# A change to a kernel

A Trainium2 kernel in Tile. Each change is traced through the code before it is run; then its result is given, and at the end why.

## The inputs

From the reference program:

~~~python
D_MODEL = 1024
BATCH = 1
SEQ = 256
DEPTH = 1
CHUNK = 64
N_META = 16
BLOCK = math.gcd(N_META, CHUNK)
N_MIXERS = 2
N_LAYERS_A = (DEPTH + N_MIXERS - 1) // N_MIXERS
N_LAYERS_B = DEPTH // N_MIXERS
EPS = 1e-6
D_FF = 2816
A_HEADS = 8
A_DK = D_MODEL // 2 // A_HEADS
A_DV = D_MODEL // A_HEADS
A_CONV = 4
A_QK = A_HEADS * A_DK
A_V = A_HEADS * A_DV
A_COLS = 2 * A_QK + 2 * A_V + 2 * A_HEADS
B_HEADS = 8
B_DK = 128
B_DV = D_MODEL // B_HEADS
B_F = B_HEADS * B_DK
B_I = B_HEADS * B_DV
B_COLS = 2 * B_F + 2 * B_I
DEPTH_2 = 2
N_A_LAYERS = DEPTH_2 // 2
N_B_LAYERS = DEPTH_2 - N_A_LAYERS
NEG_INF = -1e30
GDN_QK_HEADS = 8
GDN_V_HEADS = 16
GDN_HEAD_DIM = 128
GDN_QK_DIM = GDN_QK_HEADS * GDN_HEAD_DIM
GDN_V_DIM = GDN_V_HEADS * GDN_HEAD_DIM
GDN_CONV_DIM = 2 * GDN_QK_DIM + GDN_V_DIM
GDN_IN_DIM = GDN_CONV_DIM + GDN_V_DIM + 2 * GDN_V_HEADS
GDN_CONV_WIDTH = 4
GDN_CHUNK = 64
SWA_Q_HEADS = 16
SWA_KV_HEADS = 4
SWA_GROUP = SWA_Q_HEADS // SWA_KV_HEADS
SWA_WINDOW = 128
def setup_inputs(seed=0):
    out = dict(first_inputs(seed))
    for name, value in second_inputs(seed + 1).items():
        if name != "x":
            out[name + "_2"] = value
    return out
def setup_inputs(seed=0):
    import zlib
    import numpy as np
    out = dict(_drawn_inputs(seed))
    spreads = {}
    factors = {'a_conv_b': 3.451,
     'a_norm_w_2': 4.205,
     'a_out_norm_w_2': 6.774,
     'kv_norm_w_2': 8.0,
     'b_norm_w_2': 8.0,
     'b_sinks_2': 197.091,
     'ffn_norm_w_2': 4.184,
     'ffn_conv_b_2': 4.063,
     'final_norm_w_2': 22.533,
     'rel_bias_table_2': 3.201}
    for name, (base, spread) in spreads.items():
        noise = np.random.default_rng([zlib.crc32(name.encode()), seed]).standard_normal(out[name].shape)
        drawn = base * np.exp(spread * noise) if base else spread * noise
        out[name] = jnp.asarray(drawn.astype(out[name].dtype))
    for name, factor in factors.items():
        out[name] = (out[name] * factor).astype(out[name].dtype)
    return out
~~~

## The kernel

This version passes the check below. Parts that the changes do not touch are left out, as marked.

~~~python
import math
from contextlib import ExitStack, contextmanager
import numpy as np
import concourse.bass as bass
import concourse.tile as tile
from concourse import mybir
from concourse._compat import with_exitstack
F32 = mybir.dt.float32
F32R = mybir.dt.float32r
I32 = mybir.dt.int32
AF = mybir.ActivationFunctionType
ALU = mybir.AluOpType
AX = mybir.AxisListType
PSUM = bass.MemoryType.PSUM
DRAM = bass.MemoryType.DRAM
D = 1024
KD = 8
NM = 16
SEQ = 256
TT = NM + SEQ
KF = 22
EPS = 1e-6
NEG = -1e30
G_COL = 0
AC_W = 96
AC_B = AC_W + 32
GC_W = AC_B + 8
FC_W = GC_W + 128
FC_B = FC_W + 2 * 132
WO_C = FC_B + 88
NCOL = WO_C + 1
LOOK = 3
INVERT_COST = 55.0
GD_ORDER = [(kind, m) for kind, a, b in (("k", 0, 8), ("q", 0, 4), ("z", 0, 8), ("q", 4, 8), ("z", 8, 16), ("v", 0, 16))
            for m in range(a, b)]
K_ID = 0
K_TRI = 128
K_ML = 256
NKC = 512
class Weave:
    def __init__(self, pe, dve):
        self.pe, self.fill_dve = pe, dve
        self.now = self.dve = self.block = self.pool = 0.0
        self.done, self.fillers, self.chains, self.active, self.delayed = set(), [], [], [], []
        self.free = [0.0] * 8
    def mark(self, *name):
        self.done.add(name)
    def work(self, d, after=0.0):
        self.dve = max(self.dve, self.now + after) + d
        return self.dve
    def later(self, gen, t):
        self.delayed.append([t, gen])
    def gate(self, depth):
        while self.now < self.free[-depth]:
            yield self.free[-depth]
    def step(self):
        while self.fillers:
            try:
                r = next(self.fillers[0])
            except StopIteration:
                self.fillers.pop(0)
                return True
            self.block = 1e9
            if r is None:
                self.now += self.pe
                self.work(self.fill_dve)
                return True
            if isinstance(r, float):
                self.block = r
            return False
        self.block = 1e9
        return False
    def advance(self, c, pool):
        try:
            cost, lat, d = next(c[1])
            self.now += cost
            c[0] = (self.work(d) if d else self.now) + lat
        except StopIteration:
            pool.remove(c)
    def need(self, name):
        while name not in self.done:
            ready = [c for c in self.delayed if c[0] <= self.now]
            if ready:
                self.advance(ready[0], self.delayed)
            elif not self.step():
                self.now = min([c[0] for c in self.delayed] + [self.block])
    def run(self, conc):
        while self.chains or self.active or self.delayed or self.fillers:
            for c in list(self.chains):
                if len(self.active) < conc and all(d in self.done for d in c[0]):
                    self.active.append([self.now, c[1]])
                    self.chains.remove(c)
            pick = None
            for pool in (self.delayed, self.active):
                for c in pool:
                    if pick is None and c[0] <= self.now:
                        pick = (c, pool)
            if pick is not None:
                self.advance(*pick)
            elif not self.step():
                self.now = min([c[0] for c in self.delayed + self.active] + [self.block])
@with_exitstack
def stack_kernel(ctx, tc, w, xt, cols, rows, gw, baw, rel, kc, kb, out):
    nc = tc.nc
    V, S, P_, T_ = nc.vector, nc.scalar, nc.gpsimd, nc.tensor
    const = ctx.enter_context(tc.tile_pool(name="const", bufs=1))
    wraw = ctx.enter_context(tc.tile_pool(name="wraw", bufs=4))
    wspl = ctx.enter_context(tc.tile_pool(name="wspl", bufs=5))
    act_p = ctx.enter_context(tc.tile_pool(name="act", bufs=1))
    wk = ctx.enter_context(tc.tile_pool(name="wk", bufs=2))
    sm = ctx.enter_context(tc.tile_pool(name="sm", bufs=2))
    pp = ctx.enter_context(tc.tile_pool(name="pp", bufs=1, space=PSUM))
    rot = [0]
    def ps_mm(tag=None):
        if tag is None:
            rot[0] += 1
            tag = "st" if rot[0] % 3 == 0 else "mm"
        return pp.tile([128, 512], F32, name=tag, tag=tag, bufs=2 if tag == "st" else 4)
    def ps_ax():
        return pp.tile([128, 512], F32, name="ax", tag="ax", bufs=2)
    def after(first, then):
        tc.add_manual_dep(then.ins, first.ins.name,
                          mybir.DependencyInfo(mybir.DependencyClass.NoSync, mybir.DependencyReason.DATA),
                          reason="order")
    lastw, lastmm = [None], [None]
    state = {"next": 0, "half": {}, "extra": None, "end": 0}
    NH = 2 * w.shape[0]
    whole = {}
    def in_extra(u):
        return state["extra"] is not None and u < state["end"] and u % 8 in (1, 4, 7)
    def load_half(u, raw=None):
        if raw is None:
            raw = whole.get(u)
            if raw is None:
                raw = wraw.tile([128, 1024], F32, name="raw", tag="raw")
# ... lines 136 to 140 left out
        hi = pool.tile([128, 1024], F32R, name="whi", tag="whi")
        lo = pool.tile([128, 1024], F32R, name="wlo", tag="wlo")
# ... lines 143 to 149 left out
    def more_weights(first, tiles):
        with tc.tile_pool(name="wx", bufs=3) as pool:
            state["extra"], state["end"] = pool, (first + tiles) // 8
            yield
            state["extra"] = None
    def ahead(cur, want):
        while state["next"] < NH and state["next"] <= want:
            u = state["next"]
            extra = in_extra(u)
            live = [v for v in range(cur, u) if state["half"][v][2] is (state["extra"] if extra else wspl)]
            if u > cur and len(live) >= (3 if extra else 5):
                break
            load_half(u)
            state["next"] += 1
    def wtile(base, i):
        t = base + i
        hf = t // 8
        u = hf
        for _ in range(LOOK):
            u += 1
            while u in whole:
                u += 1
        ahead(hf, u)
        hi, lo, _ = state["half"][hf]
        c = (t % 8) * 128
        return hi[:, c:c + 128], None if lo is None else lo[:, c:c + 128]
    h = act_p.tile([128, KD, TT], F32, name="h")
    xh = act_p.tile([128, KD, TT], F32R, name="xh")
    xl = act_p.tile([128, KD, TT], F32R, name="xl")
    colt = const.tile([128, NCOL], F32, name="colt")
    kct = const.tile([128, NKC], F32, name="kct")
    rowt = const.tile([128, 64], F32, name="rowt")
    nc.sync.dma_start(out=colt[:, 0:96], in_=cols[:, 0:96])
    raw0 = wraw.tile([128, 1024], F32, name="raw", tag="raw")
# ... lines 184 to 188 left out
    for u in range(1, 4):
        raws.append(wraw.tile([128, 1024], F32, name="raw", tag="raw"))
# ... lines 191 to 196 left out
    ones = const.tile([128, 128], F32, name="ones")
    V.memset(ones, 1.0)
    epsc = const.tile([128, 2], F32, name="epsc")
    V.memset(epsc[:, 0:1], EPS)
    V.memset(epsc[:, 1:2], 4.0 * EPS)
    dm0 = const.tile([128, 1], F32, name="dm0")
# ... lines 203 to 205 left out
    def consts():
        nc.sync.dma_start(out=kct[:, 128:], in_=kc[:, 128:])
        nc.sync.dma_start(out=colt[:, 96:], in_=cols[:, 96:])
    def gcol(i, k):
        return colt[:, G_COL + i * 8 + k:G_COL + i * 8 + k + 1]
    def mm3(ps, wt, x, first, last):
        hi, lo = wt
        xhh, xll = x
        T_.matmul(ps, hi, xhh, start=first, stop=False)
        T_.matmul(ps, hi, xll, start=False, stop=False)
        lastmm[0] = T_.matmul(ps, lo, xhh, start=False, stop=last)
    def proj_m(base, m, kt, rhs, T, tag=None):
        ps = ps_mm(tag)[:, :T]
        for k in range(kt):
            mm3(ps, wtile(base, m * kt + k), rhs(k), k == 0, k == kt - 1)
        return ps
# ... lines 222 to 241 left out
    def rsqrt_dve(v, n, pool):
        y = pool.tile([128, n], F32, name="rq_y")
        t = pool.tile([128, n], F32, name="rq_t")
        V.tensor_scalar(out=t.bitcast(I32), in0=v.bitcast(I32), scalar1=1, scalar2=None,
                        op0=ALU.logical_shift_right)
        V.tensor_scalar(out=y.bitcast(I32), in0=t.bitcast(I32), scalar1=-1, scalar2=0x5f3759df,
                        op0=ALU.mult, op1=ALU.add)
# ... lines 249 to 254 left out
    def warm(ps, n, dep=None):
        for _ in range(n):
            ins = T_.matmul(ps[:, 0:128], ones, ones, start=True, stop=True)
            if dep is not None:
                after(dep, ins)
    class Norm:
        def __init__(self, T, pe=False):
            self.T = T
            self.pe = [ps_ax(), ps_ax()] if pe else None
            self.acc = wk.tile([128, TT], F32, name="acc", tag="acc", bufs=2)
            self.n = 0
        def add(self, src, warm=True):
            a = self.acc[:, :self.T]
            if self.pe is not None:
                sq = wk.tile([128, TT], F32, name="sq", tag="sq", bufs=3)
# ... lines 270 to 276 left out
            else:
                sq = wk.tile([128, TT], F32, name="sq", tag="sq", bufs=3)
# ... lines 279 to 284 left out
            if self.n == 4 and warm:
                d = sm.tile([128, 1], F32, name="dmy", tag="dmy")
                S.activation(out=d, in_=a[:, 0:1], func=AF.Sqrt)
        def finish(self, half=False, act=True, fill=(0, 0)):
            T = self.T
# ... lines 290 to 293 left out
            sd = sm.tile([128, 3], F32, name="sd", tag="sd")
# ... lines 295 to 311 left out
            if act:
                S.activation(out=sd[:, :n], in_=sd[:, :n], func=AF.Sqrt)
                rt = sm.tile([128, 3], F32, name="rt", tag="rt", bufs=3)
# ... lines 315 to 324 left out
            rb = wk.tile([128, TT], F32, name="rb", tag="rb", bufs=2)
# ... lines 326 to 328 left out
    def prep(k, gi, t0):
        hk = h[:, k, t0:]
        S.activation(out=xh[:, k, t0:], in_=hk, func=AF.Identity, scale=gcol(gi, k))
        V.scalar_tensor_tensor(out=xl[:, k, t0:], in0=hk, scalar=gcol(gi, k),
                               in1=xh[:, k, t0:].bitcast(F32), op0=ALU.mult, op1=ALU.subtract)
    def prep_full(k, gi, t0, rb):
        hk = h[:, k, t0:]
        T = TT - t0
        xn = wk.tile([128, TT], F32, name="xn", tag="sq", bufs=3)
        V.scalar_tensor_tensor(out=xn[:, :T], in0=hk, scalar=gcol(gi, k), in1=rb[:, :T],
                               op0=ALU.mult, op1=ALU.mult)
        S.copy(xh[:, k, t0:], xn[:, :T])
        V.tensor_tensor(out=xl[:, k, t0:], in0=xn[:, :T], in1=xh[:, k, t0:].bitcast(F32), op=ALU.subtract)
    def rescale(gi, t0, rb):
        for k in range(KD):
            prep_full(k, gi, t0, rb)
    def xrhs(t0):
        return lambda k: (xh[:, k, t0:], xl[:, k, t0:])
    def split(dh, dl, src):
        S.copy(dh, src)
        V.tensor_tensor(out=dl, in0=src, in1=dh.bitcast(F32), op=ALU.subtract)
    def down(base, kt, rhs, T, t0, post, fin, group=0, pss=None):
        if post is None:
            def evac(m, ps):
                V.tensor_tensor(out=h[:, m, t0:], in0=ps, in1=h[:, m, t0:], op=ALU.add)
                fin(m)
# ... lines 355 to 358 left out
        with tc.tile_pool(name="yg", bufs=1) as yp:
            yg = yp.tile([128, KD, TT], F32, name="yg")
            def evac(m, ps):
                nrm.add(ps)
                S.activation(out=yg[:, m, :T], in_=ps, func=AF.Identity, scale=gcol(gi, m))
            proj(base, KD, kt, rhs, T, evac, group)
            _, rb = nrm.finish(half, fill=(3, 8))
            for m in range(KD):
                t = wk.tile([128, TT], F32, name="t1", tag="t1", bufs=2)
# ... lines 368 to 370 left out
    def ffn(base, T, t0, rb, conv, post, fin, group=4, gi=None):
        with tc.tile_pool(name="hid", bufs=1) as hp, more_weights(base, 66 * KD):
            hh = hp.tile([128, KF, T], F32R, name="hh")
            hl = hp.tile([128, KF, T], F32R, name="hl")
            pend = {}
            def evac(m, ps):
# ... lines 377 to 379 left out
                t = wk.tile([128, TT], F32, name="fu", tag=f"fu{m % 2}", bufs=3 - m % 2)[:, :T]
                if conv is None:
                    V.tensor_tensor(out=t, in0=ps, in1=rb[:, :T], op=ALU.mult)
                else:
                    c = j + KF * (m % 2)
                    wc = lambda tap: colt[:, FC_W + conv * 132 + tap * 44 + c:FC_W + conv * 132 + tap * 44 + c + 1]
                    if m < group:
                        zr = wk.tile([128, TT], F32, name="zr", tag="sq", bufs=3)[:, :T]
# ... lines 388 to 420 left out
    def fin(m):
        prep(m, 2, 0)
        if m == KD - 1:
            for k in range(KD):
                n1.add(h[:, k, :])
# ... lines 426 to 429 left out
    def lnsig(x, n, pool, dep=None):
        a = pool.tile([128, n], F32, name="lg_a")
        V.scalar_tensor_tensor(out=a, in0=x, scalar=-1.0, in1=x, op0=ALU.mult, op1=ALU.max)
        e = pool.tile([128, n], F32, name="lg_e")
        ins = S.activation(out=e, in_=a, func=AF.Exp, scale=-1.0)
        if dep is not None:
            after(dep, ins)
        V.tensor_scalar(out=a, in0=e, scalar1=2.0, scalar2=None, op0=ALU.add)
        V.reciprocal(a, a)
        y = pool.tile([128, n], F32, name="lg_y")
        V.tensor_tensor(out=y, in0=e, in1=a, op=ALU.mult)
        V.tensor_tensor(out=a, in0=y, in1=y, op=ALU.mult)
        V.tensor_scalar(out=e, in0=a, scalar1=1.0 / 17.0, scalar2=None, op0=ALU.mult)
        for d in (15, 13, 11, 9, 7, 5, 3):
            V.scalar_tensor_tensor(out=e, in0=e, scalar=1.0 / d, in1=a, op0=ALU.add, op1=ALU.mult)
        V.scalar_tensor_tensor(out=e, in0=e, scalar=1.0, in1=y, op0=ALU.add, op1=ALU.mult)
        return e
    n2 = Norm(SEQ)
    def fin(m):
        prep(m, 4, NM)
        if m == KD - 1:
            for k in range(KD):
                n2.add(h[:, k, NM:])
    with tc.tile_pool(name="ml", bufs=1) as mp, tc.tile_pool(name="mw", bufs=2) as mq, more_weights(base, 32 * KD):
        qk = mp.tile([128, 8, TT], F32, name="qk")
        va = mp.tile([128, 3, 8, 130], F32, name="va")
        hh = mp.tile([128, 8, SEQ], F32R, name="mhh")
        hl = mp.tile([128, 8, SEQ], F32R, name="mhl")
        P_.memset(va[:, :, :, 128:130], 1.0)
        gwt = mp.tile([128, KD, 16], F32, name="gwt")
        nc.gpsimd.dma_start(out=gwt, in_=gw)
        gwh = mp.tile([128, KD, 16], F32R, name="gwh")
        gwl = mp.tile([128, KD, 16], F32R, name="gwl")
        split(gwh, gwl, gwt)
        def ev_qk(m, ps):
            c = (4, 5, 6, 7, 0, 1, 2, 3)[m]
            zr = wk.tile([128, TT], F32, name="zr", tag="fu0", bufs=3)
            V.tensor_tensor(out=zr, in0=ps, in1=rb, op=ALU.mult)
            wc = lambda tap: colt[:, AC_W + tap * 8 + c:AC_W + tap * 8 + c + 1]
            y = wk.tile([128, TT], F32, name="cy", tag="fu1", bufs=2)
            S.activation(out=y, in_=zr, func=AF.Identity, scale=wc(3), bias=colt[:, AC_B + c:AC_B + c + 1])
            for d in (1, 2, 3):
                V.scalar_tensor_tensor(out=y[:, d:], in0=zr[:, :TT - d], scalar=wc(3 - d), in1=y[:, d:],
                                       op0=ALU.mult, op1=ALU.add)
            lastsilu[0] = S.activation(out=qk[:, c, :], in_=y, func=AF.Silu)
        def ev_v(m, ps):
            vr = wk.tile([128, TT], F32, name="vr", tag="fu0", bufs=3)
            V.tensor_tensor(out=vr, in0=ps, in1=rb, op=ALU.mult)
            pt = ps_ax()
            T_.transpose(pt[:, 0:128], vr[:, NM:NM + 128], ident)
            T_.transpose(pt[:, 128:256], vr[:, NM + 128:], ident)
            T_.transpose(pt[:16, 256:384], vr[:, 0:NM], ident)
            S.copy(va[:, 1:3, m, 0:128], pt[:, 0:256].rearrange("p (a b) -> p a b", a=2))
            S.copy(va[:16, 0, m, 0:128], pt[:16, 256:384])
        proj(base, 4, KD, xrhs(0), TT, ev_v, group=4)
        def vp(m):
            ev_v(m, proj_m(base, vpos[m], KD, xrhs(0), TT))
        def kqp(m):
            ev_qk(m, proj_m(base, kqpos[m], KD, xrhs(0), TT))
# ... lines 489 to 491 left out
        g_sb = mp.tile([128, 3, 16], F32, name="g_sb")
# ... lines 493 to 495 left out
        gr = mp.tile([16, TT], F32, name="gr")
        V.tensor_tensor(out=gr, in0=psg[:16, :TT], in1=rb[:16, :], op=ALU.mult)
# ... lines 498 to 502 left out
        V.tensor_tensor(out=g_sb, in0=pgt[:, 0:48].rearrange("p (a b) -> p a b", a=3),
                        in1=rowt[:, 0:16].unsqueeze(1).to_broadcast([128, 3, 16]), op=ALU.add)
        fx = mp.tile([128, 24], F32, name="fx")
        V.tensor_copy(fx.rearrange("p (a b) -> p a b", a=3), g_sb[:, :, 8:16])
        lg = lnsig(fx, 24, mp)
        lf = mp.tile([128, 3, 8], F32, name="lf")
        lff = lf.rearrange("p a b -> p (a b)")
        V.tensor_scalar(out=fx, in0=fx, scalar1=0.0, scalar2=None, op0=ALU.min)
        V.scalar_tensor_tensor(out=lff, in0=lg, scalar=-2.0, in1=fx, op0=ALU.mult, op1=ALU.add)
# ... lines 512 to 520 left out
        F_ = mp.tile([128, 2, 8], F32, name="F_")
        V.tensor_copy(F_, psf[:, 8:24].rearrange("p (a b) -> p a b", a=2))
        G_ = mp.tile([128, 3, 8], F32, name="G_")
        V.scalar_tensor_tensor(out=G_[:16, 0, :], in0=psf[:16, 0:8], scalar=-1.0, in1=g_sb[:16, 0, 0:8],
                               op0=ALU.mult, op1=ALU.add)
        V.scalar_tensor_tensor(out=G_[:, 1:3, :], in0=psf[:, 8:24].rearrange("p (a b) -> p a b", a=2), scalar=-1.0,
                               in1=g_sb[:, 1:3, 0:8], op0=ALU.mult, op1=ALU.add)
# ... lines 528 to 533 left out
        gt = mp.tile([8, TT], F32, name="gt")
        V.tensor_copy(gt, pst[:8, :TT])
        mt = mp.tile([8, TT], F32, name="mt")
        V.tensor_tensor_scan(out=mt, data0=gt, data1=gt, initial=0.0, op0=ALU.max, op1=ALU.max)
# ... lines 538 to 542 left out
        M_ = mp.tile([128, 2, 8], F32, name="M_")
        V.tensor_copy(M_, psm[:, 0:16].rearrange("p (a b) -> p a b", a=2))
        wms, wxs, pns, ogs = {}, {}, {}, {}
        def exp_after(ins):
            after(lastsilu[0], ins)
        def sc(hd):
# ... lines 549 to 556 left out
            wx = mq.tile([128, 384], F32, name="wx", tag="wx", bufs=3)
# ... lines 558 to 562 left out
            wm = mq.tile([16, 256], F32, name="wm", tag="wm", bufs=3)
# ... lines 564 to 570 left out
        def num(hd):
# ... lines 572 to 579 left out
            dn = sm.tile([128, 2], F32, name="dn", tag="dn")
# ... lines 581 to 584 left out
            hb = mq.tile([128, 2, 128], F32, name="hb", tag="hb")
# ... lines 586 to 588 left out
        def fin_head(hd):
            hb = pns.pop(hd)
            pt = ps_ax()
            for i in range(2):
                T_.transpose(pt[:, i * 128:i * 128 + 128], hb[:, i, :], ident)
            y = mq.tile([128, 256], F32, name="my", tag="my")
            V.scalar_tensor_tensor(out=y, in0=ogs.pop(hd), scalar=1.0, in1=pt[:, 0:256], op0=ALU.add, op1=ALU.mult)
            split(hh[:, hd, :], hl[:, hd, :], y)
        def ogp(m):
            ps = proj_m(base, ogpos[m], KD, xrhs(NM), SEQ)
            t = wk.tile([128, TT], F32, name="ot", tag="fu0", bufs=3)
            V.tensor_tensor(out=t[:, :SEQ], in0=ps, in1=rb[:, NM:], op=ALU.mult)
            og = mq.tile([128, SEQ], F32, name="og", tag="og", bufs=6)
            S.activation(out=og, in_=t[:, :SEQ], func=AF.Tanh, scale=0.5)
            ogs[m] = og
# ... lines 604 to 606 left out
        em = mp.tile([128, 2, 8], F32, name="em")
        V.tensor_tensor(out=em, in0=F_, in1=M_, op=ALU.add)
        exp_after(S.activation(out=em, in_=em, func=AF.Exp, scale=-1.0))
        V.tensor_scalar(out=em, in0=em, scalar1=2.0, scalar2=None, op0=ALU.mult)
# ... lines 611 to 625 left out
    gdr = ctx.enter_context(tc.tile_pool(name="gdr", bufs=1, space=DRAM))
    UG = 4 * 129 * 32
    ud = [gdr.tile([16, UG], F32, name=f"ud{i}") for i in range(2)]
    gcd = gdr.tile([16, 256], F32, name="gcd")
    xyd = [gdr.tile([64, 32, 64], F32, name=f"xyd{i}") for i in range(2)]
    n3 = []
    gv = ctx.enter_context(ExitStack())
    gvp = gv.enter_context(tc.tile_pool(name="gv", bufs=1))
    gx_ = gvp.tile([128, 4096], F32, name="gx", tag="Vn")
# ... lines 635 to 637 left out
    def fin(m):
        S.activation(out=xg[:, m, :], in_=h[:, m, NM:], func=AF.Identity, scale=gcol(6, m))
        if m == 0:
            n3.append(Norm(SEQ, True))
        n3[0].add(h[:, m, NM:])
# ... lines 643 to 646 left out
    with tc.tile_pool(name="gd", bufs=1) as gp, tc.tile_pool(name="gw", bufs=2) as gq:
        def unit():
            return gp.tile([128, SEQ], F32, name="u1k", tag="u1k", bufs=55)
        def unit_r():
            return gp.tile([128, SEQ], F32R, name="u1k", tag="u1k", bufs=55)
        Vn = gvp.tile([128, 2, 16, 128], F32, name="Vn", tag="Vn")
# ... lines 653 to 656 left out
        def conv4(c, ps, scaled=True):
            if not scaled:
                zr = wk.tile([128, TT], F32, name="zr", tag="sq", bufs=3)[:, :SEQ]
                V.tensor_tensor(out=zr, in0=ps, in1=rb[:, :SEQ], op=ALU.mult)
                ps = zr
            wc = lambda tap: colt[:, GC_W + tap * 32 + c:GC_W + tap * 32 + c + 1]
            y = wk.tile([128, TT], F32, name="gy", tag="fu0", bufs=3)[:, :SEQ]
            S.activation(out=y, in_=ps, func=AF.Copy, scale=wc(3))
            for d in (1, 2, 3):
                V.scalar_tensor_tensor(out=y[:, d:], in0=ps[:, :SEQ - d], scalar=wc(3 - d), in1=y[:, d:],
                                       op0=ALU.mult, op1=ALU.add)
            return y
        pos = {km: i for i, km in enumerate(GD_ORDER)}
        fill = Weave(pe=0.32, dve=0.14)
        nfill = [0]
        def ps_fill(late):
            if not late:
                return ps_mm()
            nfill[0] += 1
            return ps_mm("st") if nfill[0] % 3 else ps_ax()
        tanh0 = [None]
        def tanh_silu(dst, y):
            t = wk.tile([128, TT], F32, name="vs", tag="fu1", bufs=2)[:, :SEQ]
            tanh0[0] = S.activation(out=t, in_=y, func=AF.Tanh, scale=0.5)
            V.scalar_tensor_tensor(out=dst, in0=t, scalar=1.0, in1=y, op0=ALU.add, op1=ALU.mult)
        def ev_qk(m, ps):
            y = conv4((m + 8) % 16, ps, m >= 4)
            dst = unit()
            (kT if m < 8 else qT)[m % 8] = dst
            tanh_silu(dst, y)
            t = fill.work(1.2 if m >= 4 else 1.55)
            fill.free.append(t)
            fill.later(sumsq(m, dst), fill.work(0.34, t + 0.6 - fill.now) + 0.3)
        def sumsq(m, src):
            sq = wk.tile([128, TT], F32, name="sq", tag="sq", bufs=3)
            S.activation(out=sq[:, :SEQ], in_=src, func=AF.Square)
            yield 0.0, 1.0, 0.0
            for i in range(2):
                T_.matmul(pss[:, i * 16 + m:i * 16 + m + 1], sq[:, i * 128:i * 128 + 128], ones[:, 0:1],
                          start=True, stop=True)
            fill.mark("q", m)
            yield 0.43, 0.0, 0.0
        def qkp(m):
            late = ("g",) in fill.done
            yield from fill.gate(3)
            ps = ps_fill(late)[:, :SEQ]
            b0 = base + pos["kq"[m // 8], m % 8] * KD
            for k in range(KD):
                mm3(ps, wtile(b0, k), xrhs(NM)(k), k == 0, k == KD - 1)
                yield
            ev_qk(m, ps)
# ... lines 708 to 720 left out
        def vt(m, y):
            while ("n",) not in fill.done:
                yield 0.0, 0.5, 0.0
            pt = ps_ax()
            for i in range(2):
                T_.transpose(pt[:, i * 128:i * 128 + 128], y[:, i * 128:i * 128 + 128], ident)
            for i in range(2):
                S.activation(out=Vn[:, i, m, :], in_=pt[:, i * 128:i * 128 + 128], func=AF.Copy,
                             scale=nkh[:, i, m // 2:m // 2 + 1])
            fill.mark("v", m)
            yield 0.43, 0.0, 0.0
        bar = gp.tile([32, SEQ], F32, name="bar")
        bab = gp.tile([128, 2, 32], F32, name="bab")
        def first():
            pss4 = [ps_mm()[:, :SEQ] for _ in range(4)]
            for k in range(KD):
# ... lines 737 to 746 left out
        def gates():
            yield 0.0, 0.8, 0.0
            pbt = ps_ax()
            for i in range(2):
                T_.transpose(pbt[:, i * 32:i * 32 + 32], bar[:, i * 128:i * 128 + 128], ident[:32, :32])
            V.tensor_copy(bab, pbt[:, 0:64].rearrange("p (a b) -> p a b", a=2))
            yield 0.2, 0.3, 0.2
            fill.mark("b")
        ssk = gp.tile([128, 2, 8], F32, name="ssk")
        nq2 = gp.tile([128, 2, 8], F32, name="nq2")
        nk = gp.tile([128, 2, 8], F32, name="nk")
        nkh = gp.tile([128, 2, 8], F32, name="nkh")
        rk2 = gp.tile([128, 2, 8], F32, name="rk2")
        ax_ = gp.tile([128, 2, 16], F32, name="ax_")
        ea = gp.tile([128, 16], F32, name="ea")
        gg = gp.tile([128, 2, 16], F32, name="gg")
        bt = gp.tile([128, 2, 16], F32, name="bt")
        cc = gp.tile([128, 2, 16], F32, name="cc")
        cn = gp.tile([128, 2, 16], F32, name="cn")
        gc = gp.tile([128, 2, 16], F32, name="gc")
        gx = gp.tile([128, 16], F32, name="gx")
        def norms():
            psv = pss[:, 0:32].rearrange("p (a b) -> p a b", a=2)
            V.tensor_scalar(out=ssk, in0=psv[:, :, 0:8], scalar1=4.0 * EPS, scalar2=None, op0=ALU.add)
            sskf = ssk.rearrange("p a b -> p (a b)")
            rk = rsqrt_dve(sskf, 16, gp)
            V.tensor_tensor(out=nk.rearrange("p a b -> p (a b)"), in0=sskf, in1=rk, op=ALU.mult)
            V.tensor_scalar(out=nkh, in0=nk, scalar1=0.5, scalar2=None, op0=ALU.mult)
            V.reciprocal(rk2.rearrange("p a b -> p (a b)"), sskf)
            fill.mark("n")
            yield 0.0, 0.0, 2.4
        def norms_q():
            psv = pss[:, 0:32].rearrange("p (a b) -> p a b", a=2)
            V.tensor_scalar(out=nq2, in0=psv[:, :, 8:16], scalar1=4.0 * EPS, scalar2=4.0 * 128.0 * EPS,
                            op0=ALU.add, op1=ALU.mult)
            yield 0.0, 0.0, 0.1
            fill.mark("nq")
        gct = gp.tile([16, SEQ], F32, name="gct")
        gcb = {}
        def gload(vh):
            if vh < 16:
                gcb[vh] = unit()
                nc.sync.dma_start(out=gcb[vh], in_=bass.AP(tensor=gcd.tensor, offset=gcd.offset + 256 * vh,
                                                           ap=[[0, 128], [1, 256]]))
        def gates2():
            V.tensor_tensor(out=ax_, in0=bab[:, :, 16:32],
                            in1=rowt[:, 16:32].unsqueeze(1).to_broadcast([128, 2, 16]), op=ALU.add)
            axf = ax_.rearrange("p a b -> p (a b)")
            lg = lnsig(axf, 32, gp)
            V.tensor_scalar(out=axf, in0=axf, scalar1=0.0, scalar2=None, op0=ALU.max)
            V.scalar_tensor_tensor(out=axf, in0=lg, scalar=2.0, in1=axf, op0=ALU.mult, op1=ALU.add)
            after(tanh0[0], S.activation(out=ea, in_=rowt[:, 32:48], func=AF.Exp))
            V.scalar_tensor_tensor(out=gg, in0=ax_, scalar=-1.0, in1=ea.unsqueeze(1).to_broadcast([128, 2, 16]),
                                   op0=ALU.mult, op1=ALU.mult)
            S.activation(out=bt, in_=bab[:, :, 0:16], func=AF.Exp, scale=-1.0)
            btf = bt.rearrange("p a b -> p (a b)")
            V.tensor_scalar(out=btf, in0=btf, scalar1=1.0, scalar2=None, op0=ALU.add)
            V.reciprocal(btf, btf)
            for i in range(2):
                V.tensor_tensor(out=cc[:, i, :].rearrange("p (a b) -> p a b", b=2),
                                in0=bt[:, i, :].rearrange("p (a b) -> p a b", b=2),
                                in1=rk2[:, i, :].unsqueeze(2).to_broadcast([128, 8, 2]), op=ALU.mult)
            V.tensor_scalar(out=cn, in0=cc, scalar1=-1.0, scalar2=None, op0=ALU.mult)
            yield 0.0, 1.5, 3.6
            pgc = ps_ax()
            for i in range(2):
                T_.matmul(pgc[:, i * 16:i * 16 + 16], tri, gg[:, i, :], start=True, stop=True)
            T_.matmul(pgc[:, 32:48], ones, gg[:, 0, :], start=True, stop=True)
            V.tensor_copy(gc, pgc[:, 0:32].rearrange("p (a b) -> p a b", a=2))
            V.tensor_tensor(out=gx, in0=pgc[:, 32:48], in1=gc[:, 0, :], op=ALU.subtract)
            yield 0.3, 0.3, 0.2
            pgt = ps_ax()
            for i in range(2):
                T_.transpose(pgt[:16, i * 128:i * 128 + 128], gc[:, i, :], ident)
            S.copy(gct, pgt[:16, 0:256])
            nc.sync.dma_start(out=gcd, in_=gct)
            yield 0.43, 2.5, 0.0
            gload(0)
            gload(1)
            gload(2)
            yield 0.0, 2.5, 0.0
            fill.mark("g")
        N21, A, zs, hhs, hls = {}, {}, {}, {}, {}
        def urows(g):
            t = ud[g // 16]
            return bass.AP(tensor=t.tensor, offset=t.offset + (g % 16) * UG, ap=[[128, 128], [UG, 2], [1, 128]])
        def zp(m):
            yield from fill.gate(3)
# ... lines 835 to 839 left out
            t = wk.tile([128, TT], F32, name="zt", tag="fu1", bufs=2)[:, :SEQ]
# ... lines 841 to 844 left out
            fill.free.append(fill.work(0.34, 0.7))
            fill.mark("z", m)
        def stage1(q8):
            kt, qt = kT.pop(q8), qT.pop(q8)
# ... lines 849 to 854 left out
            pqm = gq.tile([128, 2, 128], F32, name="pqm", tag="pqm", bufs=1)
            V.tensor_tensor(out=pqm, in0=pq[:, 0:384].rearrange("p (a b) -> p a b", a=3)[:, 0:3:2, :],
                            in1=tri.unsqueeze(1).to_broadcast([128, 2, 128]), op=ALU.mult)
            U, A[q8], N21[q8] = [unit(), unit()], [unit(), unit(), unit()], unit()
            for j in range(2):
                vh = 2 * q8 + j
                pg = gcb.pop(vh)
                dc = gq.tile([128, 384], F32, name="dc", tag="dc", bufs=2)
                for i in range(2):
                    S.activation(out=dc[:, i * 256:i * 256 + 128], in_=pg[:, i * 128:i * 128 + 128], func=AF.Relu,
                                 scale=-1.0, bias=gc[:, i, vh:vh + 1])
                S.activation(out=dc[:, 128:256], in_=pg[:, 128:256], func=AF.Exp, bias=gx[:, vh:vh + 1])
                dv = dc.rearrange("p (a b) -> p a b", a=3)[:, 0:3:2, :]
                S.activation(out=dv, in_=dv, func=AF.Exp, scale=-1.0)
                for i in range(2):
                    V.scalar_tensor_tensor(out=U[j][:, i * 128:i * 128 + 128], in0=pk[:, i * 256:i * 256 + 128],
                                           scalar=cn[:, i, vh:vh + 1], in1=dc[:, i * 256:i * 256 + 128],
                                           op0=ALU.mult, op1=ALU.mult)
                nc.sync.dma_start(out=urows(4 * q8 + 2 * j), in_=U[j])
# ... lines 874 to 877 left out
                V.tensor_tensor(out=A[q8][j].rearrange("p (a b) -> p a b", a=2), in0=pqm, in1=dv, op=ALU.mult)
                gload(vh + 3)
                fill.work(1.9)
                yield 0.64, 0.3, 0.0
        def front(hf):
            for q8 in range(4 * hf, 4 * hf + 4):
                while ("q", 8 + q8) not in fill.done:
                    yield 0.0, 0.5, 0.0
                yield from stage1(q8)
            fill.mark("s", hf)
        B = gp.tile([128, 32, 32], F32, name="B", tag="B")
        Z = gp.tile([128, 32, 32, 2], F32, name="Z", tag="Z")
        P_.memset(Z, 0.0)
        P_.memset(Z.rearrange("p a b t -> p (a b t)")[:, 0:2048:66], 1.0)
        tmp = gp.tile([128, 256], F32, name="tmp")
        lastinv = [None]
        xyt = [gp.tile([128, 4, 256], F32, name=f"XY{i}") for i in range(3)]
        for t in xyt:
            P_.memset(t, 0.0)
        def invert(hf):
            p0 = 64 * hf
            pr = slice(p0, p0 + 64)
            X, Y = Z[pr, :, :, 0], Z[pr, :, :, 1]
            nc.sync.dma_start(out=B[pr], in_=bass.AP(tensor=ud[hf].tensor, offset=ud[hf].offset,
                                                     ap=[[129 * 32, 64], [128, 32], [1, 32]]))
            first = None
            for i in range(31):
                n = 31 - i
                t = tmp[pr, 0:n * (i + 1)].rearrange("p (r j) -> p r j", r=n)
                ins = P_.tensor_tensor(out=t, in0=X[:, i, 0:i + 1].unsqueeze(1).to_broadcast([64, n, i + 1]),
                                 in1=B[pr, i, i + 1:32].unsqueeze(2).to_broadcast([64, n, i + 1]), op=ALU.mult)
                if first is None and lastinv[0] is not None:
                    after(lastinv[0], ins)
                first = ins
                P_.tensor_tensor(out=X[:, i + 1:32, 0:i + 1], in0=X[:, i + 1:32, 0:i + 1], in1=t, op=ALU.add)
            lastinv[0] = P_.tensor_copy(Y, X.rearrange("p i j -> p j i"))
            nc.gpsimd.dma_start(out=xyd[hf], in_=Z[pr].rearrange("p a b t -> p a (b t)"))
            fill.pool = max(fill.pool, fill.dve + 3.0) + INVERT_COST
            yield 0.0, fill.pool + 4.0 - fill.now, 0.0
            fill.mark("i", hf)
        def levels(q8):
            u = [unit(), unit()]
            for j in range(2):
                nc.sync.dma_start(out=u[j], in_=urows(4 * q8 + 2 * j))
            if q8 < 6:
                XY = xyt[q8 % 3]
            elif q8 == 6:
                XY = gp.tile([128, 4, 256], F32, name="XY", tag="B")
                P_.memset(XY, 0.0)
            else:
                XY = gp.tile([128, 2048], F32, name="XY", tag="Z")[:, 0:1024].rearrange("p (g c) -> p g c", g=4)
                P_.memset(XY, 0.0)
            src = xyd[q8 // 4]
            for a in range(4):
                ins = nc.sync.dma_start(out=XY[32 * a:32 * a + 32, :, 64 * a:64 * a + 64], in_=bass.AP(
                    tensor=src.tensor, offset=src.offset + (16 * (q8 % 4) + a) * 2048,
                    ap=[[64, 32], [4 * 2048, 4], [1, 64]]))
                after(lastw[0], ins)
            xyv = XY.rearrange("p g (c t) -> p g c t", t=2)
            X, Y = xyv[:, :, :, 0], xyv[:, :, :, 1]
            yield 0.0, 3.0, 0.0
            def us(g, r0, nr, c0, ncl):
                return u[g // 2][r0:r0 + nr, (g % 2) * 128 + c0:(g % 2) * 128 + c0 + ncl]
            r32 = unit()[:, 0:128].rearrange("p (g n) -> p g n", g=4)
            pr = ps_mm("mm")
            for b in (0, 64):
                for g in range(4):
                    ins = T_.matmul(pr[b + 32:b + 64, g * 32:g * 32 + 32], us(g, b, 32, b + 32, 32), X[b:b + 32, g, b:b + 32],
                                    start=True, stop=True)
                    if b == 0 and g == 0:
                        after(lastmm[0], ins)
            for b in (32, 96):
                S.copy(r32[b:b + 32], pr[b:b + 32, 0:128].rearrange("p (g n) -> p g n", g=4))
            yield 0.5, 0.9, 0.0
            px = ps_mm("mm")
            for b in (0, 64):
                for g in range(4):
                    T_.matmul(px[b:b + 32, g * 32:g * 32 + 32], r32[b + 32:b + 64, g, :],
                              Y[b + 32:b + 64, g, b + 32:b + 64], start=True, stop=True)
                for g in range(4):
                    T_.matmul(px[b + 32:b + 64, g * 32:g * 32 + 32], Y[b + 32:b + 64, g, b + 32:b + 64],
                              r32[b + 32:b + 64, g, :], start=True, stop=True)
            for b in (0, 64):
                V.tensor_copy(Y[b:b + 32, :, b + 32:b + 64], px[b:b + 32, 0:128].rearrange("p (g n) -> p g n", g=4))
                V.tensor_copy(X[b + 32:b + 64, :, b:b + 32],
                              px[b + 32:b + 64, 0:128].rearrange("p (g n) -> p g n", g=4))
            yield 1.0, 0.4, 0.8
            r64 = unit().rearrange("p (g n) -> p g n", g=4)
            pr = ps_mm("mm")
            for g in range(4):
                T_.matmul(pr[64:128, g * 64:g * 64 + 64], us(g, 0, 64, 64, 64), X[0:64, g, 0:64], start=True, stop=True)
            S.copy(r64[64:128], pr[64:128, 0:256].rearrange("p (g n) -> p g n", g=4))
            yield 0.43, 0.7, 0.0
            px = ps_mm("mm")
            for g in range(4):
                T_.matmul(px[0:64, g * 64:g * 64 + 64], r64[64:128, g, :], Y[64:128, g, 64:128], start=True, stop=True)
            V.tensor_copy(Y[0:64, :, 64:128], px[0:64, 0:256].rearrange("p (g n) -> p g n", g=4))
            yield 0.43, 0.4, 0.3
            yield from solve(q8, Y)
# ... lines 977 to 1004 left out
        def outp(q8, pc):
            aa = A.pop(q8)
            po = ps_mm("mm")
            ss = sm.tile([128, 4], F32, name="ss", tag="ss")
# ... lines 1009 to 1019 left out
            rv = sm.tile([128, 4], F32, name="rv", tag="rv")
            V.scalar_tensor_tensor(out=rv.rearrange("p (j i) -> p j i", j=2),
                                   in0=ss.rearrange("p (j i) -> p j i", j=2), scalar=4.0 / 128.0,
                                   in1=nq2[:, :, q8].unsqueeze(1).to_broadcast([128, 2, 2]),
                                   op0=ALU.mult, op1=ALU.add)
            ro = rsqrt_dve(rv, 4, sm)
# ... lines 1026 to 1031 left out
            for j in range(2):
                vh = 2 * q8 + j
                fill.need(("z", vh))
                y = gq.tile([128, 256], F32, name="gyo", tag="gyo", bufs=1)
                V.scalar_tensor_tensor(out=y, in0=pt[:, j * 256:j * 256 + 256], scalar=colt[:, WO_C:WO_C + 1],
                                       in1=zs.pop(vh), op0=ALU.mult, op1=ALU.mult)
                hhs[vh], hls[vh] = unit_r(), unit_r()
                split(hhs[vh], hls[vh], y)
            yield 0.85, 0.8, 1.5
            fill.mark("h", q8)
        base_o = base + 48 * KD
        def op_all():
            while any(("v", m) not in fill.done for m in range(16)):
                yield ("v",)
            acc = [ps_mm("st"), ps_mm("st"), ps_ax(), ps_ax()]
            pss = [acc[j // 2][:, (j % 2) * SEQ:(j % 2) * SEQ + SEQ] for j in range(KD)]
            for k in range(16):
                while ("h", k // 2) not in fill.done:
                    yield ("h", k // 2)
                for j in range(KD):
                    mm3(pss[j], wtile(base_o, KD * k + j), (hhs[k], hls[k]), k == 0 and j % 2 == 0, k == 15 and j % 2 == 1)
                    yield
            for j in range(KD):
                ev_o(j, pss[j])
        def ev_o(m, ps):
            V.tensor_tensor(out=h[:, m, NM:], in0=ps, in1=h[:, m, NM:], op=ALU.add)
            prep(m, 9, NM)
            n4.add(h[:, m, NM:])
        first()
        gen = {"k": qkp, "q": lambda m: qkp(8 + m), "v": vp, "z": zp}
        fill.fillers = [gen[kind](m) for kind, m in GD_ORDER[4:]] + [op_all()]
        fill.chains = [([("q", 4)], gates()), ([("q", m) for m in range(8)], norms()),
                       ([("q", m) for m in range(8, 16)], norms_q()), ([("n",), ("b",)], gates2()),
                       ([("g",)], front(0)), ([("s", 0)], invert(0)), ([("s", 0)], front(1)),
                       ([("s", 1), ("i", 0)], invert(1))]
        for q8 in range(8):
            cond = [("i", q8 // 4)]
            if 3 <= q8 < 6:
                cond.append(("h", q8 - 3))
            fill.chains.append((cond, levels(q8)))
        fill.run(6)
        base += 64 * KD
# ... lines 1074 to 1076 left out
    def fin(m):
        prep(m, 7, NM)
        n5.add(h[:, m, NM:])
    bctx = ctx.enter_context(ExitStack())
    bp = bctx.enter_context(tc.tile_pool(name="bias", bufs=1))
    relt = bp.tile([32, 16], F32, name="relt")
    kbt = bp.tile([33, 384], F32, name="kbt")
    msk = bp.tile([16, 384], F32, name="msk")
    bv = bp.tile([16, 384], F32, name="bv")
    Tb = bp.tile([128, 16, 256], F32, name="Tb")
    bvd = gdr.tile([16, 16, 384], F32, name="bvd")
    def bias_in():
        nc.gpsimd.dma_start(out=relt, in_=rel)
        nc.gpsimd.dma_start(out=kbt, in_=kb)
        nc.gpsimd.dma_start(out=msk, in_=bass.AP(tensor=kb.tensor, offset=kb.offset + 32 * 384, ap=[[0, 16], [1, 384]]))
    def bias_rows():
        pb = ps_ax()
        T_.matmul(pb[:16, 0:384], relt, kbt[:32, :], start=True, stop=True)
        V.tensor_tensor(out=bv, in0=pb[:16, 0:384], in1=msk, op=ALU.add)
        nc.gpsimd.dma_start(out=bvd.rearrange("q h x -> h q x"), in_=bv.unsqueeze(1).to_broadcast([16, 16, 384]))
    def bias_tile(a):
        nc.gpsimd.dma_start(out=Tb[16 * a:16 * a + 16], in_=bass.AP(
            tensor=bvd.tensor, offset=bvd.offset + 127 - 16 * a, ap=[[16 * 384 - 1, 16], [384, 16], [1, 256]]))
    background[:] = [bias_in, lambda: None, bias_rows, lambda: None] + [lambda a=a: bias_tile(a) for a in range(8)]
    ffn(base, SEQ, NM, rb, 0, None, fin, gi=9)
# ... lines 1102 to 1104 left out
    def fin(m):
        prep(m, 10, NM)
        n6.add(h[:, m, NM:])
    with more_weights(base, 20 * KD), tc.tile_pool(name="at", bufs=1) as ap_, tc.tile_pool(name="aw", bufs=2) as aq:
        kk = ap_.tile([128, 2, SEQ], F32, name="kk")
        vt = ap_.tile([128, 2, 256], F32, name="vt")
        hh = ap_.tile([128, 8, SEQ], F32R, name="ahh")
        hl = ap_.tile([128, 8, SEQ], F32R, name="ahl")
        def ev_kv(m, ps):
            if m < 2:
                V.tensor_tensor(out=kk[:, m, :], in0=ps, in1=rb[:, :SEQ], op=ALU.mult)
            else:
                t = wk.tile([128, TT], F32, name="vtt", tag="fu0", bufs=3)[:, :SEQ]
                S.copy(t, ps)
                pt = ps_ax()
                for i in range(2):
                    T_.transpose(pt[:, i * 128:i * 128 + 128], t[:, i * 128:i * 128 + 128], ident)
                for i in range(2):
                    S.activation(out=vt[:, i, (m - 2) * 128:(m - 2) * 128 + 128], in_=pt[:, i * 128:i * 128 + 128],
                                 func=AF.Copy, scale=rt[:, i:i + 1])
# ... lines 1125 to 1129 left out
        def qp(m):
            ps = proj_m(base, m, KD, xrhs(NM), SEQ)
            qt = aq.tile([128, SEQ], F32, name="qt", tag="qt", bufs=3)
            V.tensor_tensor(out=qt, in0=ps, in1=rb[:, :SEQ], op=ALU.mult)
            qts[m] = qt
        def hq_of(m, hf):
            return (m if m < 4 else m + 4) + 4 * hf
        def sco(m):
            qt = qts.pop(m)
            h0 = hq_of(m, 0)
            mx = sm.tile([128, 2, 2], F32, name="mx", tag="mx")
            ss = []
            for hf in range(2):
# ... lines 1143 to 1149 left out
                s = aq.tile([128, 384], F32, name="s", tag="s", bufs=4)
# ... lines 1151 to 1157 left out
            nm = sm.tile([128, 2, 2], F32, name="nm", tag="nm")
            dn = sm.tile([128, 2, 2], F32, name="adn", tag="adn", bufs=3)
            es = sm.tile([128, 2, 2], F32, name="es", tag="es")
# ... lines 1161 to 1174 left out
        def pv(m):
            ss, dn = pts.pop(m)
            pTs = []
            for hf in range(2):
# ... lines 1179 to 1181 left out
                pT = aq.tile([128, 384], F32, name="pT", tag="pT", bufs=3)
# ... lines 1183 to 1194 left out
            on = aq.tile([128, 256], F32, name="on", tag="on", bufs=2)
# ... lines 1196 to 1226 left out
    with tc.tile_pool(name="fo", bufs=1) as fp:
        o = [fp.tile([128, 2, SEQ], F32, name=f"o{k}") for k in range(KD // 2)]
# ... lines 1229 to 1233 left out
def _tiles(wm, order, group=0):
    k, m = wm.shape
    t = wm.reshape(k // 128, 128, m // 128, 128).transpose(2, 0, 1, 3)[order]
    return np.concatenate([t[:group].transpose(1, 0, 2, 3).reshape(-1, 128, 128), t[group:].reshape(-1, 128, 128)])
def _buckets():
    n = np.arange(128)
    nf = np.maximum(n, 1).astype(np.float32)
    large = 16 + (np.log(nf / np.float32(16)) / np.float32(math.log(8.0)) * np.float32(16)).astype(np.int32)
    return np.where(n < 16, n, np.minimum(large, 31))
# ... lines 1243 to 1297 left out
def kernel(**inputs):
# ... lines 1299 to 1303 left out
    for n, a in arrs.items():
        arrays[f"in_{n}"] = a
        args[n] = nc.dram_tensor(f"in_{n}", a.shape, mybir.dt.from_np(a.dtype), kind="ExternalInput").ap()
    out = nc.dram_tensor("out_t", (128, 8, SEQ), F32, kind="ExternalOutput").ap()
# ... lines 1308 to 1314 left out
~~~

## The check

Each version is built for the chip and then run in the instruction-level simulator with its race detector on. The run must end, and the outputs must be finite and agree with the reference within bounds. A version can fail by a data race, a semaphore race, a deadlock, NaN or inf, wrong values, a read of memory that it has not written, or a refusal by the build. The simulator fills memory that was never written with NaN and refuses most reads of bytes that still belong to an earlier tile. Tile gives a tile its slot at its first write; tiles of one tag take their slots in the order in which the code first writes them, while other ready work may be reordered; a deadlock over slots is found when the kernel is built.

## Change 1, to the kernel above

~~~diff
--- before.py
+++ after.py
@@ -30,7 +30,6 @@
 WO_C = FC_B + 88
 NCOL = WO_C + 1
 LOOK = 3
-INVERT_COST = 55.0
 GD_ORDER = [(kind, m) for kind, a, b in (("k", 0, 8), ("q", 0, 4), ("z", 0, 8), ("q", 4, 8), ("z", 8, 16), ("v", 0, 16))
             for m in range(a, b)]
 K_ID = 0
@@ -40,7 +39,7 @@
 class Weave:
     def __init__(self, pe, dve):
         self.pe, self.fill_dve = pe, dve
-        self.now = self.dve = self.block = self.pool = 0.0
+        self.now = self.dve = self.block = 0.0
         self.done, self.fillers, self.chains, self.active, self.delayed = set(), [], [], [], []
         self.free = [0.0] * 8
     def mark(self, *name):
@@ -786,7 +785,7 @@
         def gload(vh):
             if vh < 16:
                 gcb[vh] = unit()
-                nc.sync.dma_start(out=gcb[vh], in_=bass.AP(tensor=gcd.tensor, offset=gcd.offset + 256 * vh,
+                P_.dma_start(out=gcb[vh], in_=bass.AP(tensor=gcd.tensor, offset=gcd.offset + 256 * vh,
                                                            ap=[[0, 128], [1, 256]]))
         def gates2():
             V.tensor_tensor(out=ax_, in0=bab[:, :, 16:32],
@@ -819,7 +818,7 @@
             for i in range(2):
                 T_.transpose(pgt[:16, i * 128:i * 128 + 128], gc[:, i, :], ident)
             S.copy(gct, pgt[:16, 0:256])
-            nc.sync.dma_start(out=gcd, in_=gct)
+            P_.dma_start(out=gcd, in_=gct)
             yield 0.43, 2.5, 0.0
             gload(0)
             gload(1)
@@ -870,7 +869,7 @@
                     V.scalar_tensor_tensor(out=U[j][:, i * 128:i * 128 + 128], in0=pk[:, i * 256:i * 256 + 128],
                                            scalar=cn[:, i, vh:vh + 1], in1=dc[:, i * 256:i * 256 + 128],
                                            op0=ALU.mult, op1=ALU.mult)
-                nc.sync.dma_start(out=urows(4 * q8 + 2 * j), in_=U[j])
+                P_.dma_start(out=urows(4 * q8 + 2 * j), in_=U[j])
                 V.tensor_tensor(out=N21[q8][:, j * 128:j * 128 + 128], in0=pk[:, 128:256], in1=dc[:, 128:256],
                                 op=ALU.mult)
                 V.tensor_tensor(out=A[q8][2][:, j * 128:j * 128 + 128], in0=pq[:, 128:256], in1=dc[:, 128:256],
@@ -890,35 +889,32 @@
         P_.memset(Z, 0.0)
         P_.memset(Z.rearrange("p a b t -> p (a b t)")[:, 0:2048:66], 1.0)
         tmp = gp.tile([128, 256], F32, name="tmp")
-        lastinv = [None]
         xyt = [gp.tile([128, 4, 256], F32, name=f"XY{i}") for i in range(3)]
         for t in xyt:
             P_.memset(t, 0.0)
-        def invert(hf):
-            p0 = 64 * hf
-            pr = slice(p0, p0 + 64)
-            X, Y = Z[pr, :, :, 0], Z[pr, :, :, 1]
-            nc.sync.dma_start(out=B[pr], in_=bass.AP(tensor=ud[hf].tensor, offset=ud[hf].offset,
-                                                     ap=[[129 * 32, 64], [128, 32], [1, 32]]))
-            first = None
+        def invert():
+            X, Y = Z[:, :, :, 0], Z[:, :, :, 1]
+            for hf in range(2):
+                P_.dma_start(out=B[64 * hf:64 * hf + 64], in_=bass.AP(
+                    tensor=ud[hf].tensor, offset=ud[hf].offset, ap=[[129 * 32, 64], [128, 32], [1, 32]]))
+            yield 0.0, 6.0, 0.0
             for i in range(31):
                 n = 31 - i
-                t = tmp[pr, 0:n * (i + 1)].rearrange("p (r j) -> p r j", r=n)
-                ins = P_.tensor_tensor(out=t, in0=X[:, i, 0:i + 1].unsqueeze(1).to_broadcast([64, n, i + 1]),
-                                 in1=B[pr, i, i + 1:32].unsqueeze(2).to_broadcast([64, n, i + 1]), op=ALU.mult)
-                if first is None and lastinv[0] is not None:
-                    after(lastinv[0], ins)
-                first = ins
-                P_.tensor_tensor(out=X[:, i + 1:32, 0:i + 1], in0=X[:, i + 1:32, 0:i + 1], in1=t, op=ALU.add)
-            lastinv[0] = P_.tensor_copy(Y, X.rearrange("p i j -> p j i"))
-            nc.gpsimd.dma_start(out=xyd[hf], in_=Z[pr].rearrange("p a b t -> p a (b t)"))
-            fill.pool = max(fill.pool, fill.dve + 3.0) + INVERT_COST
-            yield 0.0, fill.pool + 4.0 - fill.now, 0.0
-            fill.mark("i", hf)
+                t = tmp[:, 0:n * (i + 1)].rearrange("p (r j) -> p r j", r=n)
+                V.tensor_tensor(out=t, in0=X[:, i, 0:i + 1].unsqueeze(1).to_broadcast([128, n, i + 1]),
+                                in1=B[:, i, i + 1:32].unsqueeze(2).to_broadcast([128, n, i + 1]), op=ALU.mult)
+                V.tensor_tensor(out=X[:, i + 1:32, 0:i + 1], in0=X[:, i + 1:32, 0:i + 1], in1=t, op=ALU.add)
+                if i % 3 == 2:
+                    yield 0.0, 0.0, 2.1
+            V.tensor_copy(Y, X.rearrange("p i j -> p j i"))
+            for hf in range(2):
+                P_.dma_start(out=xyd[hf], in_=Z[64 * hf:64 * hf + 64].rearrange("p a b t -> p a (b t)"))
+            yield 0.0, 5.0, 1.4
+            fill.mark("i")
         def levels(q8):
             u = [unit(), unit()]
             for j in range(2):
-                nc.sync.dma_start(out=u[j], in_=urows(4 * q8 + 2 * j))
+                P_.dma_start(out=u[j], in_=urows(4 * q8 + 2 * j))
             if q8 < 6:
                 XY = xyt[q8 % 3]
             elif q8 == 6:
@@ -929,10 +925,9 @@
                 P_.memset(XY, 0.0)
             src = xyd[q8 // 4]
             for a in range(4):
-                ins = nc.sync.dma_start(out=XY[32 * a:32 * a + 32, :, 64 * a:64 * a + 64], in_=bass.AP(
+                P_.dma_start(out=XY[32 * a:32 * a + 32, :, 64 * a:64 * a + 64], in_=bass.AP(
                     tensor=src.tensor, offset=src.offset + (16 * (q8 % 4) + a) * 2048,
                     ap=[[64, 32], [4 * 2048, 4], [1, 64]]))
-                after(lastw[0], ins)
             xyv = XY.rearrange("p g (c t) -> p g c t", t=2)
             X, Y = xyv[:, :, :, 0], xyv[:, :, :, 1]
             yield 0.0, 3.0, 0.0
@@ -1062,11 +1057,10 @@
         fill.fillers = [gen[kind](m) for kind, m in GD_ORDER[4:]] + [op_all()]
         fill.chains = [([("q", 4)], gates()), ([("q", m) for m in range(8)], norms()),
                        ([("q", m) for m in range(8, 16)], norms_q()), ([("n",), ("b",)], gates2()),
-                       ([("g",)], front(0)), ([("s", 0)], invert(0)), ([("s", 0)], front(1)),
-                       ([("s", 1), ("i", 0)], invert(1))]
+                       ([("g",)], front(0)), ([("s", 0)], front(1)), ([("s", 1)], invert())]
         for q8 in range(8):
-            cond = [("i", q8 // 4)]
-            if 3 <= q8 < 6:
+            cond = [("i",)]
+            if q8 >= 3:
                 cond.append(("h", q8 - 3))
             fill.chains.append((cond, levels(q8)))
         fill.run(6)
~~~

### Trace

1. Hunks in order.
 - `INVERT_COST` and `self.pool` are deleted (planner bookkeeping only).
 - `gload` and the `gcd` store move from `nc.sync` to `P_`. They touch `gcb` units (tag `u1k`, 55 slots) and the DRAM tile `gcd`.
 - The `U[j]` store into `urows` moves to `P_` (DRAM `ud`).
 - `invert(hf)`, two runs on `P_` over 64 partitions, becomes one `invert()` on `V` over 128 partitions. It touches `B`, `Z`, `tmp`, `xyd`. `lastinv` is deleted.
 - In `levels`, the `u` and `XY` loads move to `P_`, and the `after(lastw[0], ins)` edge goes.
 - Chains: `front(0)`, `front(1)`, `invert()`. Levels are gated on `("i",)`, and on `("h", q8 - 3)` for every q8 >= 3.

2. Do the deleted names have readers left? `INVERT_COST`, `fill.pool` and `lastinv` were used together in the old `invert`, which is gone. In `advance(self, c, pool)` and `run`, `pool` is a local name. No printed line still reads them.

3. Marks: `fill.mark("i")` calls `self.done.add(name)` with name = `("i",)`, and the condition is `[("i",)]`, so they match. `front` marks `("s", 0)` and `("s", 1)`, and the conditions ask for exactly those. Each new yield is a 3-tuple, as `cost, lat, d = next(c[1])` expects.

4. Can the Python planner spin for ever? After `("s",1)`, `invert()` starts and yields 6.0. It yields again at i = 2, 5, ..., 29 (ten times), then 5.0, then marks. Levels 0, 1, 2 become eligible. Level 3 needs h0, level 4 h1, level 5 h2, level 6 h3, level 7 h4. Each refers to a lower q8, so there is no cycle. Active chains are capped at 6. A chain enters `active` only when its conditions hold, so gated levels occupy no place. `op_all` waits for h from lower levels through its own yields, and `fill.need(("z", vh))` drives fillers that precede `op_all`. The planner ends.

5. Inversion shapes.
 - i = 0: n = 31, `tmp[:, 0:31]` viewed as 31 x 1; in0 is `X[:, 0, 0:1]` broadcast to [128, 31, 1]; in1 is `B[:, 0, 1:32]` broadcast to the same.
 - i = 15: n = 16, 16 x 16 = 256, exactly the width of `tmp`.
 - i = 30: n = 1, 1 x 31.
 - The update touches `X[:, i + 1:32, 0:i + 1]`. Row i is complete after trip i - 1, as before.
 The in-place add has identical input and output patterns. It has two SBUF inputs, and the Trainium skill's vector page says `tensor_tensor` has no 2-port mode, so the warning there on split-half overlap does not apply. Arithmetic is fp32, and the formula is unchanged.

6. Are the vector operands legal? All are SBUF fp32 starting at partition 0, so both SBUF inputs start in one quadrant and the hang condition that the page gives for differing quadrants cannot arise. Partition step is one row; X has an element step of 2 from the interleaving with Y. The in1 broadcast step of 0 is an ordinary free-dimension step. No PSUM is involved.

7. Who writes B, all 128 partitions? Two DMAs: `B[0:64]` from `ud[0]` and `B[64:128]` from `ud[1]`. The source pattern is `[[129 * 32, 64], [128, 32], [1, 32]]`. The last block starts at 63 x 4128 = 260064, its row 31 starts 3968 further, and its last element is 264063. UG = 4 x 129 x 32 = 16512, and 16 x 16512 = 264192, so it is inside. Are those bytes written? The pattern is the old one. `urows(g)` writes 128 rows of 128 at g x 16512, which is 16384 elements, and as many again at (g + 1) x 16512. Block 4g + c starts at g x 16512 + c x 4128, that is row 32c, column 32c. For c = 3 its last element is 12384 + 3968 + 31 = 16383, the last written. No pad is read.

8. Ordering of U store against B load: is it lost when both leave `sync`? Same-queue DMAs never ordered it; the DMA page says that neither queue nor engine does, and a completion semaphore must. `ud` is a pool tile, and Tile records RAW through its access history. In code order all 16 U stores precede the loads, because `invert()` is gated on `("s", 1)`, and front(0) also ended before that since `front(1)` needs `("s", 0)`. The dependency is therefore seen as read-after-write. The same holds for `gcd`: store, yield, then `gload(0..2)`, later `gload(vh + 3)`.

9. `Z` initialisation: the two `P_.memset` calls precede V's first read in code and form cross-engine RAW edges. After the loop `V.tensor_copy(Y, ...)` fills every Y position, transposed within each partition. The two stores take partitions 0-63 to `xyd[0]` and 64-127 to `xyd[1]`, each [64, 32, 64]. Their source steps partitions only in dim 0.

10. Levels: q8 = 0 reads `xyd[0]` blocks 0-15; q8 = 3 blocks 48-63; q8 = 4 `xyd[1]` blocks 0-15; q8 = 7 blocks 48-63. Index `(16 * (q8 % 4) + a) * 2048` with a step of 4 x 2048 over g reaches block 63 at most. Both stores come before the `("i",)` mark, so every read follows its write in code.

11. Buffer reuse. `xyt[q8 % 3]`: level 3 reuses slot 0 after h0, level 5 slot 2 after h2. The diagonals are reloaded and the two lower or upper parts rewritten; zero areas stay zero. Level 6 takes tag `B`: 4 x 256 x 4 = 4096 bytes against 32 x 32 x 4 = 4096. Level 7 takes tag `Z`: 2048 x 4 = 8192 bytes, equal. B's last reader is the i = 30 multiply and Z's last readers are the two stores; all are emitted before `("i",)`, so the release does not wait on anything behind the new tile. Both new tiles are memset before partial DMA writes, so nothing unwritten is read.

12. Could the `u1k` slots deadlock? After both fronts: A 24, N21 8, zs 16, total 48 (z allocation is partly left out; 16 is what `zs.pop(vh)` implies). Levels 0-2 add 6 `u` units, 54. The first r32 makes 55, and level 1's r32 waits. Level 0's r32 is released by its px matmuls, which need the fourth `mm` bank: pr0, pr1, pr2, px0 are four of four. That work needs no later unit, so it proceeds. Before, the same three levels were released together by `("i", 0)`, after front(1) had a planned 55 units of pool time to finish. The new gates hold levels 6 and 7 back further, lowering pressure. `solve` is left out, so the exact peak cannot be formed.

13. Are these transfers allowed from GpSimd? They are plain fp32 SBUF/DRAM copies, with no transpose or cast. The B load is 64 x 32 = 2048 short runs per half. By the carveout of 16 KiB per partition with 16-byte descriptors, 16 partitions hold about 16384 entries for all 16 engines together, and the 2048 runs are split over those engines, so it fits. The DVE port lock only delays descriptor writing, and the page gives this as a stall.

14. Removed edge `after(lastw[0], ins)`: it was `NoSync`, tied to weight-load order on the old queue. XY reads nothing of the weights, and no wait for data goes with it. `lastinv` likewise ordered two inversions that are now one.

15. Weighing: no step found a fault. The riskiest new access is the pair of `P_` loads into `B` over DRAM rows stored by `P_`; it closes by `([("s", 1)], invert())` together with Tile's tracking of `ud`. The remaining doubt is slot pressure in `u1k` under altered interleaving with `solve` unseen. The forecast is that the version passes.

Verdict before the run: it passes the check (chance of passing: 86 in 100).

### Result

The version passed the check. It also gave the right result on a Trainium2 chip.

## Why change 1 passed

A near version deadlocked:

~~~text
DeadlockException: Deadlock detected!
Tile u1k_9306 (needed by I-9308, InstDMACopy from kernel.py::917) is waiting for a slot of tag 'u1k' (without tag= or offset=, a tile's tag is its name) of pool 'gd' (bufs=55); all of that tag's slots are held by u1k_7428, u1k_7474, u1k_7514, u1k_7555, u1k_7597, u1k_7620, u1k_7621, u1k_7622, u1k_7623, u1k_7666, u1k_7667, u1k_7668, u1k_7669, u1k_7712, u1k_7713, u1k_7714, u1k_7715, u1k_7758, u1k_7759, u1k_7760, u1k_7761, u1k_7793, u1k_7829, u1k_7865, u1k_8015, u1k_8016, u1k_8017, u1k_8018, u1k_8074, u1k_8075, u1k_8076, u1k_8077, u1k_8150, u1k_8151, u1k_8152, u1k_8153, u1k_8195, u1k_8231, u1k_827 [cut]
[cut]
~~~

From that version to this one:

~~~diff
--- before.py
+++ after.py
@@ -1061,5 +1061,5 @@
         for q8 in range(8):
             cond = [("i",)]
-            if 3 <= q8 < 6:
+            if q8 >= 3:
                 cond.append(("h", q8 - 3))
             fill.chains.append((cond, levels(q8)))
~~~

The dangerous place is the pool tag `u1k` with 55 slots. When the one inversion marks `("i",)`, A holds 24 units, N21 holds 8 and zs likely 16: 48 in all.

Each `levels` starts with `u = [unit(), unit()]`. In the near version the test `3 <= q8 < 6` left levels 6 and 7 with only `("i",)`. Levels 0, 1, 2, 6 and 7 could then start together and ask for 10 units, 58 against 55. Levels 0 to 2 bring the count to 54 and level 6's first load takes the 55th. Its second load waits ahead of the `r32` that level 0 needs in order to go on and free units. The message agrees: an `InstDMACopy` needs a `u1k` slot and all are held. It does not name the level; that it is level 6 follows from the count and is likely.

`if q8 >= 3:` makes level 6 wait for `("h", 3)` and level 7 for `("h", 4)`. Three levels start, 54 units are held, and level 0's `r32` gets the last slot.

The original kernel had `3 <= q8 < 6` too. There levels 6 and 7 waited for `("i", 1)`, planned at least `INVERT_COST` after `("i", 0)`.

The deciding rule, slots given at first write in code order, is the stated check; the count is from the code.

The trace in hindsight. Step 12 decided it: 48 units, 54 with levels 0 to 2, 55 with the first `r32`, and gates that "hold levels 6 and 7 back further". It did not count the ungated case: 10 first units and 58 against 55, so the gate's necessity stayed unproved.

Step 15 put "The riskiest new access is the pair of `P_` loads into `B`" first and named slot pressure only as the remaining doubt. The near version shows that the tightest place is `u1k`, where one slot remains after three level starts.

Step 12 took 16 zs units from partly left-out code, and left the peak in `solve` open. Step 14's "tied to weight-load order" rests on left-out lines. The pass settles the doubt over `u1k` pressure for this build. The chip run gave the right result too.

To carry over. When a change merges the marks that release groups of coroutines, count the pool slots that all newly eligible ones take in their first step, added to those already held, and check that the oldest can still get its next slot.
